# A change to a kernel

A Trainium2 kernel in Tile. Each change is traced through the code before it is run; then its result is given, and at the end why.

## The inputs

From the reference program:

~~~python
D_MODEL = 2048
BATCH = 1
SEQ = 256
DEPTH = 2
SGU_CHUNK = 128
SGU_GROUPS = 8
SGU_HEAD = 128
SGU_WIDTH = SGU_GROUPS * SGU_HEAD
MLA_HEADS = 8
MLA_Q_RANK = 512
MLA_KV_RANK = 512
MLA_NOPE = 128
MLA_ROPE = 64
MLA_V = 128
ROPE_THETA = 10000.0
ATTN_BLOCK = 128
HYB_IN = 2 * SGU_WIDTH + MLA_Q_RANK + MLA_KV_RANK + MLA_ROPE
HYB_MIX = SGU_WIDTH + MLA_HEADS * MLA_V
SSM_INNER = 2 * D_MODEL
SSM_HEAD_DIM = 64
SSM_HEADS = SSM_INNER // SSM_HEAD_DIM
SSM_GROUPS = 8
SSM_STATE = 128
SSM_CONV = 5
SSM_CHUNK = 256
SSM_CONV_CH = SSM_INNER + 2 * SSM_GROUPS * SSM_STATE
SSM_IN = SSM_INNER + SSM_CONV_CH + 2 * SSM_HEADS
FFN_HIDDEN = 4 * D_MODEL
N_EVEN = (DEPTH + 1) // 2
N_ODD = DEPTH // 2
EPS = 1e-6
kernel_name = 'hybrid_gmlp_mla_mamba2_adaln_encoder'
_first_inputs = setup_inputs
~~~

The reference program's inputs, by name, type and shape:

~~~text
x: float32 [1, 256, 2048]
c: float32 [1, 2048]
positions: int32 [1, 256]
ada_w: float32 [2, 2048, 12288]
ada_b: float32 [2, 12288]
norm_mix_g: float32 [2, 2048]
norm_ffn_g: float32 [2, 2048]
ffn_w1: float32 [2, 2048, 8192]
ffn_w2: float32 [2, 8192, 2048]
hyb_w_in: float32 [1, 2048, 3136]
sgu_norm_g: float32 [1, 1024]
sgu_w: float32 [1, 8, 128, 128]
sgu_b: float32 [1, 8, 128]
mla_q_norm_g: float32 [1, 512]
mla_kv_norm_g: float32 [1, 512]
mla_w_uq: float32 [1, 512, 1536]
mla_w_ukv: float32 [1, 512, 2048]
hyb_w_out: float32 [1, 2048, 2048]
ssm_w_in: float32 [1, 2048, 10368]
ssm_conv_w: float32 [1, 5, 6144]
ssm_conv_b: float32 [1, 6144]
ssm_dt_bias: float32 [1, 2, 64]
ssm_a_log: float32 [1, 2, 64]
ssm_d: float32 [1, 64]
ssm_norm_g: float32 [1, 4096]
ssm_w_out: float32 [1, 4096, 2048]
final_norm_g: float32 [2048]
~~~

## The kernel

This version passes the check below. Parts that the changes do not touch are left out, as marked.

~~~python
import math
from contextlib import ExitStack
import concourse.bass as bass
import concourse.tile as tile
from concourse import mybir
from concourse._compat import with_exitstack
F32 = mybir.dt.float32
F32R = mybir.dt.float32r
I32 = mybir.dt.int32
AF = mybir.ActivationFunctionType
ALU = mybir.AluOpType
AX = mybir.AxisListType
P = 128
S = 256
D = 2048
HALF = D // 2
KT = D // P
EPS = 1e-6
HEADS = 8
SCALE = (128 + 64) ** -0.5
GELU_C = math.sqrt(2.0 / math.pi)
PC = {}
_o = 0
for _n, _w in (
    ("mix0", 16), ("mix1", 16), ("ffn0", 16), ("ffn1", 16), ("fin", 16),
    ("sgu", 8), ("qn", 4), ("kvn", 4), ("dtb", 1), ("alog", 1),
    ("cw", 240), ("cb", 48), ("d", 32), ("sn", 32), ("adab", 192),
):
    PC[_n] = (_o, _o + _w)
    _o += _w
NPRM = _o
CC = {"ident": (0, 128), "rot": (128, 256), "invf": (256, 257), "tf": (257, 769), "tb": (769, 1281)}
NCST = 1281
SH1, SC1, G1, SH2, SC2, G2 = range(6)
ON_PE = (0, G1)
BY_TILE = ((0, SC1), (0, SH1), *((l, j) for l in range(2) for j in (SC2, SH2, G2)))
@with_exitstack
def tile_trunk(
# ... lines 39 to 47 left out
    bs: bass.AP,
    ada: bass.AP,
    w_st: bass.AP,
    w_hyb: bass.AP,
# ... lines 52 to 56 left out
):
    nc = tc.nc
    keep = ctx.enter_context(tc.tile_pool(name="keep", bufs=1))
    acts = {"A": ctx.enter_context(tc.tile_pool(name="actA", bufs=16))}
    wp = ctx.enter_context(tc.tile_pool(name="wp", bufs=3))
    ev = ctx.enter_context(tc.tile_pool(name="ev", bufs=9))
    pso = ctx.enter_context(tc.tile_pool(name="pso", bufs=4, space=bass.MemoryType.PSUM))
    ps1 = ctx.enter_context(tc.tile_pool(name="ps1", bufs=1, space=bass.MemoryType.PSUM))
    psm = ctx.enter_context(tc.tile_pool(name="psm", bufs=3, space=bass.MemoryType.PSUM))
    dram = ctx.enter_context(tc.tile_pool(name="dram", bufs=1, space=bass.MemoryType.DRAM))
    def sc(dt=F32):
        return ev.tile([P, S], dt, name="s")
    def bank():
        return psm.tile([P, 2 * S], F32, name="m")
    def pair():
        return acts["B"].tile([P, 2, S], F32, name="B")
    def flat(a):
        return a.rearrange("p a t -> p (a t)")
    cT = keep.tile([P, KT], F32, name="cT")
    nc.sync.dma_start(cT, cT_d)
    cst = keep.tile([P, 257], F32, name="cst")
# ... lines 78 to 81 left out
    x = keep.tile([P, KT, S], F32, name="x")
    for i in range(4):
        nc.sync.dma_start(x[:, 4 * i:4 * i + 4, :], xT[:, 4 * i:4 * i + 4, :])
    prm = keep.tile([P, NPRM], F32, name="prm")
    nc.sync.dma_start(prm, prm_d)
    for l, j in BY_TILE:
        if j in (SC1, SC2):
            v = prm[:, PC["adab"][0] + (l * 6 + j) * KT:PC["adab"][0] + (l * 6 + j + 1) * KT]
            nc.vector.tensor_scalar(v, v, 1.0, None, op0=ALU.add)
    def pr(name, i=None, n=1):
        a, b = PC[name]
        return prm[:, a:b] if i is None else prm[:, a + i:a + i + n]
    avg = {}
    for n in (D, 512):
        avg[n] = keep.tile([P, P], F32, name=f"avg{n}")
        nc.vector.memset(avg[n], 1.0 / n)
    epsc = keep.tile([P, 2], F32, name="epsc")
# ... lines 99 to 101 left out
    nc.scalar.activation(condT := keep.tile([P, KT], F32, name="condT"), cT, AF.Tanh, scale=0.5)
    nc.vector.scalar_tensor_tensor(condT, condT, 1.0, cT, op0=ALU.add, op1=ALU.mult)
    nc.vector.tensor_scalar(condT, condT, 0.5, None, op0=ALU.mult)
    def spread_cond(pool):
        cond = pool.tile([P, D], F32, name="cond")
        nc.gpsimd.dma_start(cond, cr_d[0].partition_broadcast(P))
        for i in range(4):
            v = cond[:, i * 512:(i + 1) * 512]
            pc = bank()
            nc.scalar.activation(pc, v, AF.Tanh, scale=0.5)
            nc.vector.scalar_tensor_tensor(v, pc, 1.0, v, op0=ALU.add, op1=ALU.mult)
        return cond
# ... lines 114 to 118 left out
    def more(*pools):
        for name, r in rings.items():
            r[1:] = [(wp, 3)] + [(pool, n[name]) for pool, n in pools if n.get(name)]
        stream["look"] = sum(n for _, n in rings["whi"][1:]) - 1
    def slot(name, width, dt=F32):
        i, pools = rings[name][0], rings[name][1:]
        rings[name][0] += 1
        i %= sum(n for _, n in pools)
        for pool, n in pools:
            if i < n:
                return pool.tile([P, width], dt, name=name, bufs=n)
            i -= n
    more()
    def load(src):
        raw = slot("raw", D)
        nc.sync.dma_start(raw, src)
        return raw
    def next_half():
# ... lines 137 to 147 left out
        if not st["cur"]:
            ada_units()
    def chunk():
        stream["used"] += 1
        return 2 * stream["used"] - 2
    def cut(w, a, n):
        st = stream
        i = w + a // HALF
        while len(st["halves"]) <= i + st["look"] and (st["cur"] or st["next"] < len(st["src"])):
            next_half()
        hi, lo = st["halves"][i]
        a %= HALF
        return hi[:, a:a + n], lo[:, a:a + n]
    def mm(o, w, s, act, first, last, clear=True):
        if o.shape[-1] == S:
            hi, lo = cut(w, s * P, P)
            for n, (a, b) in enumerate(((hi, 0), (hi, 1), (lo, 0))):
                nc.tensor.matmul(
                    o, a, act[:, b, :], start=clear and first and n == 0, stop=last and n == 2,
                    skip_group_check=True,
                )
            return
        mm_hi(o, w, s, act, first)
        mm_lo(o, w, s, act, last)
    def mm_hi(o, w, s, act, first):
        nc.tensor.matmul(o, cut(w, s * P, P)[0], flat(act), start=first, stop=False, skip_group_check=True)
    def mm_lo(o, w, s, act, last):
        nc.tensor.matmul(
            o[:, :S], cut(w, s * P, P)[1], act[:, 0, :], start=False, stop=last, skip_group_check=True
        )
    def acc_tile():
        return pso.tile([P, 2 * S], F32, name="o")
    def spare_bank():
        return ps1.tile([P, 2 * S], F32, name="p1")
# ... lines 182 to 197 left out
    def gemm4(hl, n=None, spare=True, feed=None, hook=None, single=False):
        os = [spare_bank() if spare and m == 0 else acc_tile() for m in range(4)]
        if single:
            os = [o[:, :S] for o in os]
# ... lines 202 to 220 left out
    def gemm16(hl, feed):
        banks = [spare_bank()] + [acc_tile() for _ in range(4)] + [bank() for _ in range(3)]
        os = [b[:, i * S:(i + 1) * S] for b in banks for i in range(2)]
        for k in range(KT):
            feed(k)
            w = chunk()
            for m in range(16):
                mm(os[m], w, m, hl[k], k == 0, k == KT - 1, m % 2 == 0)
        return os
    def total(o, bias=None, scale=None, out=None):
        if o.shape[-1] == S:
            r = sc() if out is None else out
            if bias is not None:
                nc.scalar.activation(r, o, AF.Identity, bias=bias)
            elif scale is not None:
                nc.scalar.activation(r, o, AF.Copy, scale=scale)
            else:
                nc.scalar.copy(r, o)
            return r
        b = sc()
        if bias is not None:
            nc.scalar.activation(b, o[:, S:], AF.Identity, bias=bias)
        elif scale is not None:
            nc.scalar.activation(b, o[:, S:], AF.Copy, scale=scale)
        else:
            nc.scalar.copy(b, o[:, S:])
        r = sc() if out is None else out
        if scale is not None:
            nc.vector.scalar_tensor_tensor(r, o[:, :S], scale, b, op0=ALU.mult, op1=ALU.add)
        else:
            nc.vector.tensor_tensor(r, o[:, :S], b, op=ALU.add)
        return r
    def split_into(hl, a):
        nc.scalar.copy(hl[:, 0, :], a)
        nc.vector.tensor_tensor(hl[:, 1, :], a, hl[:, 0, :].bitcast(F32), op=ALU.subtract)
        return hl
    def split(a, tag, pool=None):
        return split_into((pool or acts[tag]).tile([P, 2, S], F32R, name=tag), a)
    mod = {(l, j): keep.tile([P, KT], F32, name=f"mod{l}{j}") for l in range(2) for j in range(6)}
    state = {"todo": [], "rate": 0.0, "due": 0.0, "cond": None, "row": None, "pin": 0, "hold": None}
    def ada_unit(l, j, t):
        m = mod[l, j]
        raw = load(ada[(l * 6 + j) * KT + t])
        if (l, j) == ON_PE and t < KT // 2:
            if t == 0:
                state["row"] = spare_bank()
            for i in range(4):
                nc.tensor.matmul(
                    state["row"][32 * i:32 * i + 1, :], condT[:, 2 * t + i // 2:2 * t + i // 2 + 1], raw[:, i * 512:(i + 1) * 512],
                    start=t == 0, stop=t == KT // 2 - 1, skip_group_check=True,
                )
            if t == KT // 2 - 1:
                rows = state["rows"]()
                nc.gpsimd.memset(rows, 0.0)
                for i in range(4):
                    nc.scalar.copy(flat(rows)[32 * i:32 * i + 1, :], state["row"][32 * i:32 * i + 1, :])
                pt = bank()
                for i in range(4):
                    nc.tensor.transpose(pt[:, i * P:(i + 1) * P], flat(rows)[:, i * P:(i + 1) * P], ident)
                v = m[:, 0:KT // 2].rearrange("p (r b) -> p b r", b=4)
                pv = pt.rearrange("p (b d r q) -> p b d r q", b=4, d=2, q=32)
                for d, other in enumerate((pr("adab", (l * 6 + j) * KT, KT // 2).rearrange("p (r b) -> p b r", b=4), v)):
                    nc.vector.tensor_tensor(v, pv[:, :, d, :, 0], other, op=ALU.add)
            return
        if state["hold"] is None:
            ada_sum(l, j, t, raw)
        else:
            state["hold"].append((l, j, t, raw))
    def ada_sum(l, j, t, raw):
        m = mod[l, j]
        ins = nc.vector.scalar_tensor_tensor(
            raw, raw, 0.5, state["cond"], op0=ALU.mult, op1=ALU.mult, accum_out=m[:, t:t + 1]
        )
        if state["pin"]:
            state["pin"] -= 1
            tc.keep_in_program_order(ins)
        if t == KT - 1 and (l, j) not in BY_TILE:
            t0 = KT // 2 if (l, j) == ON_PE else 0
            nc.vector.tensor_tensor(m[:, t0:], m[:, t0:], pr("adab", (l * 6 + j) * KT + t0, KT - t0), op=ALU.add)
    def ada_queue(js, over, skip=0):
        state["todo"] += js
        state["rate"] = len(state["todo"]) / over
        state["due"] = -skip * state["rate"]
    def ada_units():
        state["due"] += state["rate"]
        while state["due"] >= 1.0 and state["todo"]:
            state["due"] -= 1.0
            ada_unit(*state["todo"].pop(0))
    def ada_held():
        held, state["hold"] = state["hold"] or [], None
        for u in held:
            ada_sum(*u)
    def ada_flush():
        while state["todo"]:
            ada_unit(*state["todo"].pop(0))
    def units(*js):
        return [(l, j, t) for l, j in js for t in range(KT)]
    def gains(l, name, j):
        g = keep.tile([P, KT], F32, name=f"gs{l}{name}")
        nc.vector.scalar_tensor_tensor(g, mod[l, j], 1.0, pr(name), op0=ALU.add, op1=ALU.mult)
        return g
    def sumsq(a, acc, first):
        if first:
            nc.scalar.activation(acc, a, AF.Square)
            return
        sq = sc()
        nc.scalar.activation(sq, a, AF.Square)
        nc.vector.tensor_tensor(acc, acc, sq, op=ALU.add)
    def tables():
        tc.keep_in_program_order(nc.scalar.preload_act_table_set("natural_log_exp_and_others"))
    def rsqrts(rs, vs, eps):
        for r, v in zip(rs, vs):
            nc.scalar.activation(r, v, AF.Ln, bias=eps)
        for r in rs:
            nc.scalar.activation(r, r, AF.Exp, scale=-0.5)
        for r, v in zip(rs, vs):
            t = sc()[:, :r.shape[-1]]
            nc.vector.scalar_tensor_tensor(t, v, eps, r, op0=ALU.add, op1=ALU.mult)
            nc.vector.scalar_tensor_tensor(t, t, -0.5, r, op0=ALU.mult, op1=ALU.mult)
            nc.vector.scalar_tensor_tensor(r, t, 1.5, r, op0=ALU.add, op1=ALU.mult)
    def colmean(parts, n):
        ms = bank()[:, :S]
        for i, a in enumerate(parts):
            nc.tensor.matmul(ms, avg[n], a, start=i == 0, stop=i == len(parts) - 1, skip_group_check=True)
        return ms
    def rms(parts, n):
        r = ev.tile([P, S], F32, name="rstd", bufs=1)
        rsqrts([r], [colmean(parts, n)], eps1)
        return r
    def xstats():
        return keep.tile([P, 2, S], F32, name="xacc", tag="xacc", bufs=1)
    def xstat(acc, t):
        if t == KT - 1:
            tc.keep_in_program_order(nc.vector.tensor_tensor(acc[:, 1, :], x[:, t, :], x[:, t, :], op=ALU.mult))
        else:
            sumsq(x[:, t, :], acc[:, 0, :], t == 0)
    def h_tile(t, r, gs, sh, fast=False):
        n = sc()
        nc.vector.tensor_tensor(n, x[:, t, :], r, op=ALU.mult)
        h = acts["A"].tile([P, 2, S], F32R, name="A")
        if fast:
            nc.scalar.activation(h[:, 0, :], n, AF.Identity, bias=sh, scale=gs)
            nc.vector.tensor_scalar(n, n, gs, sh, op0=ALU.mult, op1=ALU.add)
            nc.vector.tensor_tensor(h[:, 1, :], n, h[:, 0, :].bitcast(F32), op=ALU.subtract)
            return h
        nc.scalar.activation(n, n, AF.Identity, bias=sh, scale=gs)
        return split_into(h, n)
    def feeder(acc, cols):
        r = rms([acc[:, 0, :], acc[:, 1, :]], D)
        state["pin"] = 3
        hl = []
        def feed(k):
            if k == 1:
                ada_held()
            while len(hl) < min(k + 4, KT):
                t = len(hl)
                hl.append(h_tile(t, r, *cols(t), t < 2))
        return hl, feed
    def need(l, j, t):
        if (l, j, t) in state["todo"]:
            state["todo"].remove((l, j, t))
            ada_unit(l, j, t)
    def bias(l, j, t):
        i = (l * 6 + j) * KT + t
        return pr("adab")[:, i:i + 1]
    def by_tile(l, name, jc, jh, t):
        need(l, jc, t)
        need(l, jh, t)
        gs, sh = mod[l, jc][:, t:t + 1], mod[l, jh][:, t:t + 1]
        nc.vector.scalar_tensor_tensor(gs, gs, bias(l, jc, t), pr(name, t), op0=ALU.add, op1=ALU.mult)
        nc.vector.tensor_tensor(sh, sh, bias(l, jh, t), op=ALU.add)
        return gs, sh
    def columns(gs, sh):
        return lambda t: (gs[:, t:t + 1], sh[:, t:t + 1])
    def add_x(t, o, g):
        for i in range(o.shape[-1] // S):
            nc.vector.scalar_tensor_tensor(
                x[:, t, :], o[:, i * S:(i + 1) * S], g[:, t:t + 1], x[:, t, :], op0=ALU.mult, op1=ALU.add
            )
    def ffn(l, hl, feed, acc, rest, over, then=None, extra=(), done=lambda: None):
        g2 = mod[l, G2]
        with ExitStack() as es:
            fp = es.enter_context(tc.tile_pool(name="fp", bufs=1))
            b2 = None
            more(*extra, (fp, dict(raw=1, whi=1, wlo=1)))
            for half in range(2):
                hid = []
                def f1(o):
                    t = total(o)
                    nc.vector.scalar_tensor_tensor(t, t, 0.0, t, op0=ALU.max, op1=ALU.mult)
                    hid.append(split(t, "B") if len(hid) < 16 else split(t, "B2", b2))
                os = []
                if half == 0:
# ... lines 414 to 416 left out
                    b2 = es.enter_context(tc.tile_pool(name="b2", reuse_waits="tile", bufs=16))
                    ada_queue(units((l, G2)) + rest, over)
                for o in os:
                    f1(o)
                for m in range(len(os), 32):
                    f1(gemm(hl))
                for m in range(KT):
                    if half == 0:
                        need(l, G2, m)
                        nc.vector.tensor_tensor(g2[:, m:m + 1], g2[:, m:m + 1], bias(l, G2, m), op=ALU.add)
                    if half == 1 and m == KT - 1:
                        tables()
                        more()
                    add_x(m, gemm(hid, half == 1 and m == KT - 1), g2)
                    if half == 1:
                        xstat(acc, m)
                        if then is not None:
                            then(m)
    def rotary(cos, sin, pi_):
# ... lines 436 to 441 left out
        nc.vector.tensor_scalar(k, k, magic, None, op0=ALU.subtract)
        rest, e = 2.0 * math.pi, 5
        for i in range(4):
            part = math.floor(rest * 2.0 ** e) / 2.0 ** e if i < 3 else rest
            nc.vector.scalar_tensor_tensor(ang, k, -part, ang, op0=ALU.mult, op1=ALU.add)
            rest -= part
            e += 8
        lim = 3.1415925
# ... lines 450 to 456 left out
    def start(cos, sin, first, pool):
        with tc.tile_pool(name="sp", reuse_waits="tile", bufs=1) as sp:
            more((pool, dict(raw=3)), (sp, dict(raw=4)))
            pairs = []
            for i in range(8):
                sq = sp.tile([P, 2, S], F32, name="sq", bufs=3) if i else sp.tile([P, 2, S], F32, name="sq0")
                nc.scalar.activation(sq, x[:, 2 * i:2 * i + 2, :], AF.Square)
                pairs.append(sq)
                if i:
                    nc.vector.tensor_tensor(pairs[0], pairs[0], sq, op=ALU.add)
            r = rms([pairs[0][:, 0, :], pairs[0][:, 1, :]], D)
            hl, h32 = [], []
            def feed(k):
                while len(hl) < min(k + 2, KT):
                    t = len(hl)
                    gs, sh = by_tile(0, "mix0", SC1, SH1, t)
                    n = sp.tile([P, S], F32, name="h32", bufs=4)
                    nc.vector.tensor_tensor(n, x[:, t, :], r, op=ALU.mult)
                    nc.scalar.activation(n, n, AF.Identity, bias=sh, scale=gs)
                    h32.append(n)
                    hl.append(split(n, "A"))
            pi_ = sp.tile([P, S], I32, name="pi", bufs=1)
            nc.gpsimd.dma_start(pi_, pos[0].partition_broadcast(P))
            ov = [[bank(), bank()], [bank(), spare_bank()]]
            oq = [o[:, i * S:(i + 1) * S] for o in [acc_tile() for _ in range(4)] for i in range(2)]
            for kt in range(KT):
                feed(kt)
                if kt == 4:
                    rotary(cos, sin, pi_)
                if kt == KT - 2:
                    state["todo"] = first
                    for _ in range(3):
                        ada_unit(*state["todo"].pop(0))
                w = load(w_st[kt])
                for ch in range(2):
                    for tt in range(2):
                        nc.tensor.matmul(
                            ov[tt][ch], h32[kt][:, tt * P:(tt + 1) * P], w[:, ch * 512:(ch + 1) * 512],
                            start=kt == 0, stop=kt == KT - 1, skip_group_check=True,
                        )
                if kt == KT - 1:
                    more((pool, dict(raw=3)))
                    for _ in range(3):
                        next_half()
                for m in range(8):
                    nc.tensor.matmul(
                        oq[m], w[:, (8 + m) * P:(9 + m) * P], h32[kt],
                        start=kt == 0 and m % 2 == 0, stop=kt == KT - 1, skip_group_check=True,
                    )
        return hl, ov, oq
    def hybrid(acc, pool):
        cos = pool.tile([P, S], F32, name="cos")
        sin = pool.tile([P, S], F32, name="sin")
        gate = units((0, G1))
        rest = [(0, j, t) for t in range(KT) for j in (SC2, SH2)]
        gate = [gate[i // 2 + 8 * (i % 2)] for i in range(16)]
        first, rest = rest[:3], rest[3:]
        while gate:
            first += gate[:2] + rest[:1]
            gate, rest = gate[2:], rest[1:]
        first += rest
        state["todo"] = units((0, SC1), (0, SH1))
        hl, ov, oq = start(cos, sin, first, pool)
        acts["B"] = ctx.enter_context(tc.tile_pool(name="actB", reuse_waits="tile", bufs=16))
        state["rate"] = 1.0
        with ExitStack() as es:
            hp = es.enter_context(tc.tile_pool(name="hp", reuse_waits="tile", bufs=1))
            ht = es.enter_context(tc.tile_pool(name="ht", reuse_waits="tile", bufs=2))
            g1 = mod[0, G1]
            def t512():
                return ht.tile([P, 2, S], F32, name="t512", bufs=3)
            state["rows"] = t512
            accq = hp.tile([P, S], F32, name="accq")
            acck = hp.tile([P, S], F32, name="acck")
            def latent(o, t, a, name):
                r = o
                sumsq(r, a, t == 0)
                hlt = acts["B"].tile([P, 2, S], F32R, name="B")
                g = pr(name, t)
                nc.scalar.activation(hlt[:, 0, :], r, AF.Copy, scale=g)
                nc.vector.scalar_tensor_tensor(
                    hlt[:, 1, :], r, g, hlt[:, 0, :].bitcast(F32), op0=ALU.mult, op1=ALU.subtract
                )
                return hlt
            qlat = [latent(oq[t], t, accq, "qn") for t in range(4)]
            klat = [latent(oq[4 + t], t, acck, "kvn") for t in range(4)]
            wst = [flat(pair()) for _ in range(2)]
            bst = [flat(pair()) for _ in range(2)]
            for i in range(2):
                nc.gpsimd.dma_start(wst[i], wsT[:, i * 512:(i + 1) * 512])
                nc.gpsimd.dma_start(bst[i], bs[i * 512:(i + 1) * 512].partition_broadcast(P))
            vg = [[flat(pair()) for _ in range(2)] for _ in range(2)]
            for tt in range(2):
                for ch in range(2):
                    nc.scalar.copy(vg[tt][ch], ov[tt][ch])
            def rope(dst, q):
                rq = bank()[:, :S]
                nc.tensor.matmul(rq, rot, q, start=True, stop=True)
                t = sc()
                nc.vector.tensor_tensor(t, rq, sin, op=ALU.mult)
                nc.vector.tensor_tensor(dst, q, cos, op=ALU.mult)
                nc.vector.tensor_tensor(dst, dst, t, op=ALU.add)
            def gelu2(dst, src, n):
                a = sc() if n == S else flat(t512())
                nc.scalar.activation(a, src, AF.Square, scale=math.sqrt(0.044715))
                nc.vector.scalar_tensor_tensor(a, a, 1.0, src, op0=ALU.add, op1=ALU.mult)
                nc.scalar.activation(a, a, AF.Tanh, scale=GELU_C)
                nc.vector.scalar_tensor_tensor(dst, a, 1.0, src, op0=ALU.add, op1=ALU.mult)
            mv = hp.tile([P, 2, 2], F32, name="mv")
            rv = hp.tile([P, 2], F32, name="rv")
            sts = [hp.tile([P, 2, 6], F32, name=f"st{tt}") for tt in range(2)]
            def v_gelu(tt, ch):
                gelu2(vg[tt][ch], vg[tt][ch], 512)
                nc.vector.bn_stats(sts[tt][:, ch, :], vg[tt][ch])
                if ch == 1:
                    nc.vector.bn_aggr(mv[:, tt, :], sts[tt])
            rq, rk = accq, acck
            rkc = hp.tile([P, 2], F32, name="rkc")
            def norms():
                pm = bank()
                nc.tensor.matmul(pm[:, 0:S], avg[512], accq, start=True, stop=True)
                nc.tensor.matmul(pm[:, S:], avg[512], acck, start=True, stop=True)
                pk = bank()
                for tt in range(2):
                    nc.tensor.matmul(
                        pk[:, tt:tt + 1], acck[:, tt * P:(tt + 1) * P], avg[512][:, 0:1], start=True, stop=True
                    )
                rsqrts([rq, rk, rkc], [pm[:, 0:S], pm[:, S:], pk[:, 0:2]], eps1)
                rsqrts([rv], [mv[:, :, 1]], epsc[:, 1:2])
            def v_norm(tt, ch):
                nc.vector.tensor_scalar(
                    vg[tt][ch], vg[tt][ch], mv[:, tt, 0:1], rv[:, tt:tt + 1], op0=ALU.subtract, op1=ALU.mult
                )
            ug = []
            for g in range(8):
# ... lines 592 to 596 left out
                t = hp.tile([P, S], F32, name=f"u{g}")
# ... lines 598 to 604 left out
            kAB = hp.tile([P, 2, S], F32, name="kAB")
# ... lines 606 to 610 left out
            def half_a():
                if not slots:
                    t = acts["A"].tile([P, 2, S], F32, name="A")
                    slots.extend([t[:, 0, :], t[:, 1, :]])
                return slots.pop(0)
            def low_rank(lat):
                w = chunk()
                for i in range(4):
                    o = acc_tile()
                    o = o[:, :S]
                    for kt in range(4):
                        hi, lo = cut(w, (i * 4 + kt) * P, P)
                        for n, (a, b) in enumerate(((hi, 0), (hi, 1), (lo, 0))):
                            nc.tensor.matmul(
                                o, a, lat[kt][:, b, :], start=kt == 0 and n == 0, stop=kt == 3 and n == 2,
                                skip_group_check=True,
                            )
                    yield o
            mixed = []
            def gate_tile(g):
# ... lines 631 to 637 left out
                nc.vector.scalar_tensor_tensor(
                    t.rearrange("p (a i) -> p a i", a=2), pm.rearrange("p (a i) -> p a i", a=2), pr("sgu", g),
                    bst[g // 4][:, s][:, None, :].to_broadcast([P, 2, P]), op0=ALU.mult, op1=ALU.add,
                )
                nc.vector.scalar_tensor_tensor(ug[g], t, 0.5, ug[g], op0=ALU.mult, op1=ALU.mult)
            state["rate"] = 0.4
            for j in range(3):
                for i, o in enumerate(low_rank(qlat)):
                    m = 4 * j + i
                    q = half_a()
                    if m < 8:
                        nc.vector.tensor_tensor(q, o, rq, op=ALU.mult)
                        qn.append(q)
                    else:
                        r = sc()
                        nc.vector.tensor_tensor(r, o, rq, op=ALU.mult)
                        rope(q, r)
                        qr.append(q)
            for j in range(2):
                for i, o in enumerate(low_rank(klat)):
                    q = half_a()
                    nc.vector.tensor_tensor(q, o, rk, op=ALU.mult)
# ... lines 660 to 662 left out
            for ch in range(2):
                w = chunk()
                ov = [acc_tile(), acc_tile()]
                for kt in range(4):
                    hi, lo = cut(w, kt * 512, 512)
                    for tt in range(2):
                        s = slice(tt * P, (tt + 1) * P)
                        for n, (a, b) in enumerate(((0, hi), (0, lo), (1, hi))):
                            nc.tensor.matmul(
                                ov[tt], klat[kt][:, a, s], b,
                                start=kt == 0 and n == 0, stop=kt == 3 and n == 2, skip_group_check=True,
                            )
                for tt in range(2):
                    va[tt, ch] = flat(acts["A"].tile([P, 2, S], F32, name="A"))
                    nc.scalar.activation(va[tt, ch], ov[tt], AF.Copy, scale=rkc[:, tt:tt + 1])
            mixed += [split(t, "B") for t in ug]
            def head_scores(h):
                s = bank()
                sv = s.rearrange("p (a t) -> p a t", a=2)
                for qt in range(2):
                    c = slice(qt * P, (qt + 1) * P)
                    nc.tensor.matmul(sv[:, qt, :], qn[h][:, c], kn[h], start=True, stop=False, skip_group_check=True)
                    nc.tensor.matmul(
                        sv[:, qt, :], qr[h // 2][:, c], kAB[:, h % 2, :], start=False, stop=True, skip_group_check=True
                    )
                mx = ht.tile([P, 2], F32, name="mx")
                nc.vector.tensor_reduce(mx, sv, axis=AX.X, op=ALU.max)
                nc.vector.tensor_scalar(mx, mx, -SCALE, None, op0=ALU.mult)
                p = t512()
                sm = ht.tile([P, 2], F32, name="sm")
                for qt in range(2):
                    nc.scalar.activation(
                        p[:, qt, :], sv[:, qt, :], AF.Exp, bias=mx[:, qt:qt + 1], scale=SCALE, accum_out=sm[:, qt:qt + 1]
                    )
                nc.vector.reciprocal(sm, sm)
                for qt in range(2):
                    nc.scalar.activation(p[:, qt, :], p[:, qt, :], AF.Copy, scale=sm[:, qt:qt + 1])
                return p
            def head_out(h, p):
                pt = bank().rearrange("p (a t) -> p a t", a=2)
                for qt in range(2):
                    for kt in range(2):
                        nc.tensor.transpose(pt[:, kt, qt * P:(qt + 1) * P], p[:, qt, kt * P:(kt + 1) * P], ident)
                ps = t512()
                nc.scalar.copy(ps, pt)
                o = bank()[:, :S]
                for kt in range(2):
                    nc.tensor.matmul(
                        o, va[kt, h // 4][:, (h % 4) * P:(h % 4 + 1) * P], ps[:, kt, :], start=kt == 0, stop=kt == 1
                    )
                mixed.append(split(o, "B"))
            ps = {}
            state["rate"] = 1.0
            for h in range(HEADS + 1):
                if h < HEADS:
                    ps[h] = head_scores(h)
                    ada_units()
                if h > 0:
                    head_out(h - 1, ps.pop(h - 1))
            state["rate"] = 0.75
            os = gemm4(mixed, spare=False, single=True)
            for m in range(KT):
                if m == KT - 1:
                    tables()
                if m == 13:
                    state["hold"] = []
                add_x(m, os[m] if m < 4 else gemm(mixed, True), g1)
                xstat(acc, m)
    def mamba(hl, feed):
        y2 = [None] * 32
        with ExitStack() as es:
            mp = es.enter_context(tc.tile_pool(name="mp", reuse_waits="tile", bufs=1))
            mt = es.enter_context(tc.tile_pool(name="mt", reuse_waits="tile", bufs=2))
            more((mp, dict(whi=1, wlo=1)))
            tri = [pair() for _ in range(2)]
            for d in range(2):
                nc.gpsimd.dma_start(flat(tri[d]), cst_d[:, 257 + d * 512:769 + d * 512])
            hcw = mp.tile([P, 240], F32, name="hcw")
            nc.scalar.mul(hcw, pr("cw"), 0.5)
            hcb = mp.tile([P, 48], F32, name="hcb")
            nc.scalar.mul(hcb, pr("cb"), 0.5)
            xps = [mp.tile([P, S + 4], F32, name=f"xp{i}") for i in range(3)]
            for xp in xps:
                nc.gpsimd.memset(xp, 0.0)
            cnt = [0]
            def conv_silu(o, ch, dst):
                xp = xps[cnt[0] % 3]
                cnt[0] += 1
                total(o, out=xp[:, 2:2 + S])
                v = sc()
                nc.scalar.activation(
                    v, xp[:, 0:S], AF.Identity, bias=hcb[:, ch:ch + 1], scale=hcw[:, ch * 5:ch * 5 + 1]
                )
                for i in range(1, 5):
# ... lines 757 to 762 left out
            cumD = dram.tile([P, S], F32, name="cumD")
            dtT = mp.tile([P, 2, P], F32, name="dtT")
            cumT = mp.tile([P, 2, P], F32, name="cumT")
            def decay(o):
                dx = total(o, bias=pr("dtb"))
                e, s, s2, q = sc(), sc(), sc(), sc()
                both = pair()
# ... lines 770 to 781 left out
                ea = mt.tile([P, 1], F32, name="ea", bufs=1)
                nc.scalar.activation(ea, pr("alog"), AF.Exp)
                nc.vector.tensor_scalar(dA, dt, ea, -1.0, op0=ALU.mult, op1=ALU.mult)
                return dt, dA
            def sums(dt, dA):
                pt = bank()
                for i, src in enumerate((dt, dA)):
                    for tt in range(2):
                        nc.tensor.transpose(
# ... lines 791 to 807 left out
            def turn(cum):
                pn = bank()
                for tt in range(2):
                    nc.tensor.transpose(pn[:, tt * P:(tt + 1) * P], cum[:, tt * P:(tt + 1) * P], ident)
                nc.scalar.copy(flat(cumT), pn[:, :S])
            later = []
            step = [0]
            def after(n, fn, *a):
                later.append((step[0] + n, fn, a))
            def tick(n):
                step[0] = n
                due = [t for t in later if t[0] <= n]
                later[:] = [t for t in later if t[0] > n]
                for _, fn, a in due:
                    fn(*a)
            ysqs = []
            class Group:
                def __init__(self, g):
                    self.g = g
                    self.xs = [None] * 4
                    self.zt = [None] * 4
                    self.ws = {}
                    self.cu = [None] * 4
                    n = 10 * g
                    plan = [(3, self.products)] + [(5 + t, self.x_tokens, t) for t in range(4)]
                    plan += [(9 + t, self.y_tile, t) for t in range(4)]
                    plan += [(i if g else max(i, 5), self.weights, k // 2, k % 2) for k, i in enumerate((5, 6, 7, 8, 9, 10, 10, 11))]
                    plan += [(i, self.load_cu, t) for t, i in enumerate((3, 4, 7, 9))]
                    later.extend((n + i, fn, a) for i, fn, *a in plan)
                def load_cu(self, t):
                    h0 = self.g * 8 + t * 2
                    self.cu[t] = mt.tile([P, 2, 2, S], F32, name="cu", bufs=2)
                    nc.gpsimd.dma_start(
                        self.cu[t], cumD.rearrange("(d h) t -> d h t", d=2)[:, h0:h0 + 2, :].partition_broadcast(P)
                    )
                def b_tile(self, o):
                    self.bT = mt.tile([P, S], F32, name="bT", bufs=1)
                    conv_silu(o, 32 + self.g, self.bT)
                def c_tile(self, o):
                    self.cT = mt.tile([P, S], F32, name="cT", bufs=1)
                    conv_silu(o, 40 + self.g, self.cT)
                def products(self):
# ... lines 850 to 854 left out
                    cb = self.cb = mt.tile([P, 2, 384], F32, name="cb", bufs=1)
                    nc.scalar.copy(cb[:, 0, 0:256], pc[:, 0:256])
                    nc.scalar.copy(cb[:, 1, 128:384], pc[:, 256:512])
                    def side(dst, src, sign):
                        nc.gpsimd.affine_select(
                            dst, src, pattern=[[sign, P]], compare_op=ALU.is_ge, fill=0.0, base=0,
                            channel_multiplier=-sign,
                        )
# ... lines 863 to 866 left out
                def x_tile(self, t, o):
                    xt = self.xs[t] = mt.tile([P, S], F32, name="xs", bufs=4)
                    conv_silu(o, self.g * 4 + t, xt)
                def x_tokens(self, t):
                    if t == 0:
                        self.xT = mt.tile([P, 2, 512], F32, name="xT", bufs=1)
                    px = bank()
                    for tt in range(2):
                        nc.tensor.transpose(px[:, tt * P:(tt + 1) * P], self.xs[t][:, tt * P:(tt + 1) * P], ident)
                    nc.scalar.copy(
                        self.xT[:, :, t * P:(t + 1) * P], px[:, :S].rearrange("p (a q) -> p a q", a=2)
                    )
                def weights(self, t, hh):
                    h = self.g * 8 + t * 2 + hh
                    w = self.ws[t, hh] = mt.tile([P, 2, 384], F32, name="ww", bufs=4)
                    for tt in range(2):
                        fi = slice(0, 256) if tt == 0 else slice(128, 256)
                        bi = slice(0, 128) if tt == 0 else slice(0, 256)
                        nf = fi.stop - fi.start
                        nc.scalar.activation(
# ... lines 887 to 892 left out
                    nc.scalar.activation(w, w, AF.Exp, scale=-1.0)
                    for tt, cut_ in enumerate((256, 128)):
                        for d, (c0, c1) in enumerate(((0, cut_), (cut_, 384))):
                            nc.vector.scalar_tensor_tensor(
                                w[:, tt, c0:c1], w[:, tt, c0:c1], dtT[:, tt, d * 64 + h:d * 64 + h + 1],
                                self.cb[:, tt, c0:c1], op0=ALU.mult, op1=ALU.mult,
                            )
                    nc.vector.tensor_tensor(w[:, :, 0:P], w[:, :, 0:P], w[:, :, 256:384], op=ALU.add)
                def z_tile(self, t, o):
                    z = total(o, scale=0.5)
                    zt = self.zt[t] = mt.tile([P, S], F32, name="zt", bufs=3)
                    nc.scalar.activation(zt, z, AF.Tanh)
                    nc.vector.scalar_tensor_tensor(zt, zt, 1.0, z, op0=ALU.add, op1=ALU.mult)
                def y_tile(self, t):
                    j = self.g * 4 + t
                    py = spare_bank()
                    for n, (tt, i0, i1, w0) in enumerate(((0, 0, 256, 0), (1, 128, 256, 0), (1, 0, 128, 128))):
                        for hh in range(2):
                            c0 = t * P + hh * 64
                            nc.tensor.matmul(
                                py[hh * 64:(hh + 1) * 64, i0:i1], self.xT[:, tt, c0:c0 + 64],
                                self.ws[t, hh][:, tt, w0:w0 + i1 - i0], start=n == 0, stop=n == 2, skip_group_check=True,
                            )
# ... lines 916 to 918 left out
                    nc.vector.scalar_tensor_tensor(
                        y, self.xs[t], pr("d", j), py[:, :S], op0=ALU.mult, op1=ALU.add
                    )
                    nc.vector.tensor_tensor(y, y, self.zt[t], op=ALU.mult)
                    if t == 0:
                        ysqs.append(mt.tile([P, S], F32, name="ysq", bufs=4))
# ... lines 925 to 930 left out
                def norms(g0):
                    m = bank()
                    ms = [m[:, n * S:(n + 1) * S] for n in range(2)]
                    for n in range(2):
                        nc.tensor.matmul(ms[n], avg[512], ysqs[g0 + n], start=True, stop=True)
                    rsqrts(ysqs[g0:g0 + 2], ms, eps1)
                @staticmethod
                def scale_y(j):
                    nc.vector.scalar_tensor_tensor(
                        y2[j], y2[j], pr("sn", j), ysqs[j // 4], op0=ALU.mult, op1=ALU.mult
                    )
            os = gemm4(hl, KT, feed=feed, single=True)
            dt, dA = decay(os[0])
            for g in range(8):
                gr = Group(g)
                tiles_ = [gr.b_tile, gr.c_tile] + [lambda o, t=t: gr.x_tile(t, o) for t in range(4)]
                tiles_ += [lambda o, t=t: gr.z_tile(t, o) for t in range(4)]
                for i, fn in enumerate(tiles_):
                    if g == 7 and i == 8:
                        more()
                    o = os[1 + i] if g == 0 and i < 3 else gemm(hl, True)
                    if g == 0 and i == 2:
                        cum = sums(dt, dA)
                    if g == 0 and i == 5:
                        turn(cum)
                    if g > 0 or i >= 4:
# ... lines 957 to 962 left out
            Group.norms(6)
        def rest(k):
            j = 16 + k
            if j < 32:
                if j >= 24:
                    Group.scale_y(j)
                ya.append(split(y2[j], "B") if j < 31 else split_into(last, y2[j]))
        return ya, rest
    def mamba_out(ya, rest, acc, pool):
        with tc.tile_pool(name="op", reuse_waits="tile", bufs=1) as op:
            def hook(k):
                rest(k)
                if k == 6:
                    more((op, dict(raw=2)))
            os = gemm4(ya, 32, hook=hook)
            for m in range(KT):
# ... lines 979 to 981 left out
                if m == KT - 1:
                    tables()
                    more()
                add_x(m, os[m] if m < 4 else gemm(ya, m == KT - 1), mod[1, G1])
                xstat(acc, m)
            ada_flush()
    acc = xstats()
    last = keep.tile([P, 2, S], F32R, name="last")
    with tc.tile_pool(name="c1", bufs=1, side="right") as c1:
        state["cond"] = spread_cond(c1)
        cx_stack = ExitStack()
        cx = cx_stack.enter_context(tc.tile_pool(name="cx", bufs=1, reuse_waits="tile", side="right"))
# ... lines 994 to 996 left out
        acc = xstats()
        ffn(0, hl, feed, acc, units((1, SC1), (1, SH1), (1, G1), (1, SC2)), 108, extra=((cx, dict(raw=3)),), done=cx_stack.close)
        ada_flush()
    hl, feed = feeder(acc, columns(gains(1, "mix1", SC1), mod[1, SH1]))
    acc = xstats()
    ya, rest = mamba(hl, feed)
    c2 = ctx.enter_context(tc.tile_pool(name="c2", reuse_waits="tile", bufs=1))
    mamba_out(ya, rest, acc, c2)
    hl, feed = feeder(acc, lambda t: by_tile(1, "ffn1", SC2, SH2, t))
    acc = xstats()
    ffn(1, hl, feed, acc, [], 30, lambda m: nc.scalar.activation(x[:, m, :], x[:, m, :], AF.Copy, scale=pr("fin", m)))
    r = rms([acc[:, 0, :], acc[:, 1, :]], D)
    for i, j in ((0, 1), (1, 4), (4, 8), (8, 12), (12, 16)):
# ... lines 1010 to 1012 left out
_ORDER = ["xT", "cT", "cr", "pos", "prm", "cst", "wsT", "bs", "ada", "w_st", "w_hyb", "w_f1", "w_f2", "w_ssm", "w_so"]
def _layout(inp):
    import numpy as np
    f32 = np.float32
    inp = {k: np.asarray(v) for k, v in inp.items()}
    def cols(v):
        return np.asarray(v).reshape(-1, P).T
    def tiles(w):
        k, n = w.shape
        return w.reshape(k // P, P, n // P, P).transpose(2, 1, 0, 3)
    def first4(w):
        t = tiles(w[:, :512])
        t = t.reshape(4, P, -1, 4, P)
        return t.transpose(2, 1, 3, 0, 4).reshape(-1, P, KT * P)
    def first16(w):
        return w[:, :D].reshape(-1, P, D)
    def wide(w):
        k = w.shape[0]
        return w.reshape(k // 512, 4, P, 512).transpose(0, 2, 1, 3).reshape(k // 512, P, D)
    def deep(w):
        t = tiles(w)
        n = t.shape[0]
        return t.reshape(n, P, 2, KT * P).transpose(0, 2, 1, 3).reshape(2 * n, P, KT * P)
    flat = lambda t: t.reshape(t.shape[0], P, -1)
    a = {}
    a["xT"] = inp["x"][0].T.reshape(KT, P, S).transpose(1, 0, 2)
    a["cT"] = cols(inp["c"])
    a["cr"] = inp["c"]
    a["pos"] = inp["positions"]
    wc = inp["ssm_conv_w"][0]
    parts = [
        cols(inp["norm_mix_g"][0]), cols(inp["norm_mix_g"][1]), cols(inp["norm_ffn_g"][0]), cols(inp["norm_ffn_g"][1]),
        cols(inp["final_norm_g"]), cols(inp["sgu_norm_g"][0]), cols(inp["mla_q_norm_g"][0]), cols(inp["mla_kv_norm_g"][0]),
        cols(inp["ssm_dt_bias"][0].reshape(-1)), cols(inp["ssm_a_log"][0].reshape(-1)),
        wc.T.reshape(48, P, 5).transpose(1, 0, 2).reshape(P, 240), cols(inp["ssm_conv_b"][0]),
        cols(np.repeat(inp["ssm_d"][0], 64)), cols(inp["ssm_norm_g"][0]), cols(inp["ada_b"].reshape(-1)),
    ]
    a["prm"] = np.concatenate(parts, axis=1)
    rot = np.zeros((P, P), f32)
    for m in range(P):
        if m % 64 < 32:
            rot[m + 32, m] = -1.0
        else:
            rot[m - 32, m] = 1.0
    half = 32
    invf = (10000.0 ** (-np.arange(half) / half)).astype(f32)
    i = np.arange(S)
    tf = np.concatenate([(np.arange(P)[:, None] + P * t <= i[None, :]) for t in range(2)], axis=1).astype(f32)
    tb = np.concatenate([(np.arange(P)[:, None] + P * t >= i[None, :]) for t in range(2)], axis=1).astype(f32)
    a["cst"] = np.concatenate([np.eye(P, dtype=f32), rot, np.tile(invf, 4)[:, None], tf, tb], axis=1)
    a["wsT"] = inp["sgu_w"][0].transpose(2, 0, 1).reshape(P, 8 * P)
    a["bs"] = inp["sgu_b"][0].reshape(-1)
    ada = inp["ada_w"].transpose(0, 2, 1).reshape(192, P, D).copy()
    l, j = ON_PE
    ada[(l * 6 + j) * KT:(l * 6 + j) * KT + KT // 2] = (
        inp["ada_w"][l][:, j * D:j * D + D // 2].reshape(KT // 2, 2, P, D // 2).transpose(0, 2, 1, 3).reshape(KT // 2, P, D)
    )
    a["ada"] = ada
    w = inp["hyb_w_in"][0]
    u, v, q, kv, kp = np.split(w, [1024, 2048, 2560, 3072], axis=1)
    uq = inp["mla_w_uq"][0].reshape(512, HEADS, 192)
    uq = np.concatenate([uq[:, :, :128].reshape(512, -1), uq[:, :, 128:].reshape(512, -1)], axis=1)
    ukv = inp["mla_w_ukv"][0].reshape(512, HEADS, 256)
    def small(wm):
        t = tiles(wm)
        return t.reshape(t.shape[0] // 4, 4, P, 4, P).transpose(0, 2, 1, 3, 4).reshape(-1, P, D)
    wo = inp["hyb_w_out"][0]
    uv = ukv[:, :, 128:].reshape(512, 1024)
    a["w_st"] = np.concatenate([v.reshape(KT, P, 1024), q.reshape(KT, P, 512), kv.reshape(KT, P, 512)], axis=2)
    a["w_hyb"] = np.concatenate([
        flat(tiles(u)), flat(tiles(np.concatenate([kp, kp], axis=1))),
        small(uq), small(ukv[:, :, :128].reshape(512, 1024)), wide(uv[:, :512]), wide(uv[:, 512:]),
        first4(wo), flat(tiles(wo[:, 512:])),
    ])
    a["w_f1"] = np.stack([
        np.concatenate([first16(w1), flat(tiles(w1[:, D:]))]) for w1 in inp["ffn_w1"]
    ])
    a["w_f2"] = np.stack([
        np.concatenate([deep(w2[i * 2 * D:(i + 1) * 2 * D]) for i in range(2)]) for w2 in inp["ffn_w2"]
    ])
    w = inp["ssm_w_in"][0]
    z, xs, bm, cm, dt = np.split(w, [4096, 8192, 9216, 10240], axis=1)
    order = []
    for g in range(8):
        order += [bm[:, g * P:(g + 1) * P], cm[:, g * P:(g + 1) * P], xs[:, g * 512:(g + 1) * 512], z[:, g * 512:(g + 1) * 512]]
    w = np.concatenate([dt] + order, axis=1)
    a["w_ssm"] = np.concatenate([first4(w), flat(tiles(w[:, 512:]))])
    wo = inp["ssm_w_out"][0]
    a["w_so"] = np.concatenate([first4(wo), deep(wo[:, 512:])])
    return a
def kernel(**inputs):
    import numpy as _np
    import concourse.bacc as _bacc
    from concourse.bass_utils import run_bass_kernel_spmd as _run
# ... lines 1107 to 1109 left out
    for name in _ORDER:
        a = _np.ascontiguousarray(laid[name])
        arrays[f"in_{name}_dram"] = a
        args.append(nc.dram_tensor(f"in_{name}_dram", a.shape, mybir.dt.from_np(a.dtype), kind="ExternalInput").ap())
    args.append(nc.dram_tensor("out_0_dram", (P, KT, S), F32, kind="ExternalOutput").ap())
# ... lines 1115 to 1117 left out
    got = r.results[0]["out_0_dram"]
    return _np.ascontiguousarray(_np.asarray(got).reshape(P, KT, S).transpose(2, 1, 0).reshape(S, D))[None]
~~~

## The check

Each version is built for the chip and then run in the instruction-level simulator with its race detector on. The run must end, and the outputs must be finite and agree with the reference within bounds. A version can fail by a data race, a semaphore race, a deadlock, NaN or inf, wrong values, a read of memory that it has not written, or a refusal by the build. The simulator fills memory that was never written with NaN and refuses most reads of bytes that still belong to an earlier tile. Tile gives a tile its slot at its first write; tiles of one tag take their slots in the order in which the code first writes them, while other ready work may be reordered; a deadlock over slots is found when the kernel is built.

## Change 1, to the kernel above

~~~diff
--- before.py
+++ after.py
@@ -261,7 +261,8 @@
     def ada_unit(l, j, t):
         m = mod[l, j]
         raw = load(ada[(l * 6 + j) * KT + t])
-        if (l, j) == ON_PE and t < KT // 2:
+        if (l, j) == ON_PE:
+            half, t = divmod(t, KT // 2)
             if t == 0:
                 state["row"] = spare_bank()
             for i in range(4):
@@ -277,9 +278,10 @@
                 pt = bank()
                 for i in range(4):
                     nc.tensor.transpose(pt[:, i * P:(i + 1) * P], flat(rows)[:, i * P:(i + 1) * P], ident)
-                v = m[:, 0:KT // 2].rearrange("p (r b) -> p b r", b=4)
+                t0 = half * (KT // 2)
+                v = m[:, t0:t0 + KT // 2].rearrange("p (r b) -> p b r", b=4)
                 pv = pt.rearrange("p (b d r q) -> p b d r q", b=4, d=2, q=32)
-                for d, other in enumerate((pr("adab", (l * 6 + j) * KT, KT // 2).rearrange("p (r b) -> p b r", b=4), v)):
+                for d, other in enumerate((pr("adab", (l * 6 + j) * KT + t0, KT // 2).rearrange("p (r b) -> p b r", b=4), v)):
                     nc.vector.tensor_tensor(v, pv[:, :, d, :, 0], other, op=ALU.add)
             return
         if state["hold"] is None:
@@ -295,8 +297,7 @@
             state["pin"] -= 1
             tc.keep_in_program_order(ins)
         if t == KT - 1 and (l, j) not in BY_TILE:
-            t0 = KT // 2 if (l, j) == ON_PE else 0
-            nc.vector.tensor_tensor(m[:, t0:], m[:, t0:], pr("adab", (l * 6 + j) * KT + t0, KT - t0), op=ALU.add)
+            nc.vector.tensor_tensor(m, m, pr("adab", (l * 6 + j) * KT, KT), op=ALU.add)
     def ada_queue(js, over, skip=0):
         state["todo"] += js
         state["rate"] = len(state["todo"]) / over
@@ -509,11 +510,11 @@
         sin = pool.tile([P, S], F32, name="sin")
         gate = units((0, G1))
         rest = [(0, j, t) for t in range(KT) for j in (SC2, SH2)]
-        gate = [gate[i // 2 + 8 * (i % 2)] for i in range(16)]
+        gate, late = gate[:8], gate[8:]
         first, rest = rest[:3], rest[3:]
         while gate:
-            first += gate[:2] + rest[:1]
-            gate, rest = gate[2:], rest[1:]
+            first += gate[:1] + rest[:2]
+            gate, rest = gate[1:], rest[2:]
         first += rest
         state["todo"] = units((0, SC1), (0, SH1))
         hl, ov, oq = start(cos, sin, first, pool)
@@ -712,11 +713,11 @@
                     )
                 mixed.append(split(o, "B"))
             ps = {}
-            state["rate"] = 1.0
+            state["rate"] = 0.0
             for h in range(HEADS + 1):
                 if h < HEADS:
                     ps[h] = head_scores(h)
-                    ada_units()
+                    ada_unit(*late[h])
                 if h > 0:
                     head_out(h - 1, ps.pop(h - 1))
             state["rate"] = 0.75
@@ -1064,9 +1065,11 @@
     a["bs"] = inp["sgu_b"][0].reshape(-1)
     ada = inp["ada_w"].transpose(0, 2, 1).reshape(192, P, D).copy()
     l, j = ON_PE
-    ada[(l * 6 + j) * KT:(l * 6 + j) * KT + KT // 2] = (
-        inp["ada_w"][l][:, j * D:j * D + D // 2].reshape(KT // 2, 2, P, D // 2).transpose(0, 2, 1, 3).reshape(KT // 2, P, D)
-    )
+    for half in range(2):
+        a0, c0 = (l * 6 + j) * KT + half * (KT // 2), j * D + half * (D // 2)
+        ada[a0:a0 + KT // 2] = (
+            inp["ada_w"][l][:, c0:c0 + D // 2].reshape(KT // 2, 2, P, D // 2).transpose(0, 2, 1, 3).reshape(KT // 2, P, D)
+        )
     a["ada"] = ada
     w = inp["hyb_w_in"][0]
     u, v, q, kv, kp = np.split(w, [1024, 2048, 2560, 3072], axis=1)
~~~

### Trace

1. The diff, hunk by hunk.
 - `ada_unit`: every unit of (0,G1) takes the PE path; `half, t = divmod(t, KT // 2)`; touches `state["row"]` (tag p1, one slot), `condT`, `raw`.
 - Transposed result goes to `m[:, t0:t0 + 8]`, with bias columns offset by `t0`.
 - `ada_sum`: the closing bias add covers all of `m`.
 - `hybrid`: G1 units 0..7 stay in `first`, 8..15 become `late`; two `rest` units per gate unit.
 - Head loop: rate 0.0, and `ada_unit(*late[h])` replaces `ada_units()`.
 - `_layout`: both halves of the (0,G1) columns are laid out for the PE.

2. Layout and matmul. For half 1, `c0 = j*D + 1024`, and block t holds raw[p, d*1024+c] = W[(2t+d)*128+p, c0+c]. Matmul i takes `condT` column 2t + i//2 and raw columns 512i..512i+511, so d = i//2 and the column half is i%2. At t = 0 the columns are 0 and 1; at t = 3 they are 6 and 7; at t = 7 they are 14 and 15. All 16 are covered for each half. Each output is [1, 512] fp32 at partition 32i, one bank. `load` uses the original t before the divmod, so units 8..15 read rows a0 = 8..15. Consistent.

3. Transpose and bias. Transpose i gives pt[p, 128i+q'] = rows[q', 128i+p]. Row 64d+32r lands in `(b d r q)` at q = 0, and the target column is r*4+b, which is chunk column r*512+b*128+p. With t0 = 8 this writes columns 8..15, with bias `pr("adab", 16*2+8, 8)`. Each VectorE add has one PSUM input and one SBUF input, legal by the Trainium skill's page on PSUM, which allows at most one PSUM tensor input. `ada_sum` no longer sees (0,G1), so `m, m` there is only for other pairs. Closed.

4. Head-loop slots. Do `rows` and `pt` in unit 15 (h = 7) deadlock? t512 has three slots; first writes run p6, ps5, p7, rows, ps6. `ps5` ends with its matmuls, and `rows` ends with four transposes that wait on no later t512 tile. `pt` is one of three psm banks, taken after s7, and is released by two VectorE adds. Nothing printed closes a cycle.

5. Is one `state["row"]` enough for two halves? Both halves store their bank in the same entry, and half 1 replaces it at h = 0. This is sound only if unit 7 has run before `late[0]`. So the queue must be counted.

6. Position of the gate units. `first` is 3 rest units, then eight trips of (gate, rest, rest). Gate t sits at index 3 + 3t: t = 0 at 3, t = 3 at 12, t = 4 at 15, t = 7 at 24. Unit 7 has run once 25 entries are popped.

7. Pops before the heads. `start` pops three explicitly. The other visible source is the end of `next_half`, `if not st["cur"]: ada_units()`, once per source block of two halves (each HALF = 1024 wide). `look` is 3 - 1 = 2, since neither `more` entry there gives whi, so a cut of half i leaves len = i + 3.
 - In `start` three halves are made with rate 0.0: block 0 completes, no pop.
 - At rate 1.0 the u blocks (8) and the kp block (1) are consumed, blocks 0..8. The last cut is half 17, len 20, so blocks 1..9 complete: 9 pops.
 - At rate 0.4 the uq (3), nope (2) and uv (2) blocks are consumed, blocks 9..15. The last cut is half 31, len 34, so blocks 10..16 complete. `due` goes 0.4, 0.8, 1.2 (pop, 0.2), 0.6, 1.0 (pop, 0), 0.4, 0.8: 2 pops.
 Total 3 + 9 + 2 = 14, indices 0..13. Only gate units 0..3 have run.

8. Could left-out lines add pops? The bodies of the u loop, `gate_tile` and part of `next_half` are not printed. The count can be tested on the version before the change: its head loop adds 8 pops, and `gemm4(mixed, ...)` completes blocks 17..20 at 0.75 with 0.8 carried: 3.8, so 3 pops. That gives 25, exactly index 24, where PE unit 7 also sat then. So the old schedule finishes the PE half just before `add_x(0, ...)`, and the count is consistent with no hidden pops. For the changed version to be saved, 11 hidden pops would be needed before the heads; no printed line supplies them.

9. The head loop after the change. `state["rate"] = 0.0`, no `ada_units()`, and the head functions make no `cut`. No queue pop occurs. `late[0]` has t = 0 after the divmod, so `state["row"] = spare_bank()` drops the half-filled bank of units 0..3. `late[7]` evacuates the new bank and writes G1 columns 8..15 correctly.

10. After the heads. Rate 0.75, `due` 0.8: `gemm4` gives 3 pops, indices 14, 15, 16. Index 15 is gate unit 4, whose matmul has start False and goes into the bank of half 1. Popped total is 17; unit 7 at index 24 has not run. Its `if t == KT // 2 - 1` block is the only writer of G1 columns 0..7 now.

11. The read. `add_x(0, os[0], g1)` takes `g[:, 0:1]`, with `g1 = mod[0, G1]` in the `keep` pool. Columns 0..7 have no earlier write: the memset is on `rows`, not on `m`, and the old accumulate path never covered them either. Tile orders accesses the code traces; a write traced later does not come before this read. The same holds for `add_x(1)` to `add_x(7)`.

12. When would unit 7 run? Eleven pops are needed: 0.8 + 0.75n >= 11 gives n = 14, block 30, well after columns 0..7 were read. Even then its sum would mix half 1's accumulated rows with units 4..7 and lack units 0..3, so its value would be wrong too.

13. Weighing. The layout, transpose and slot use hold. The fault is the queue: eight pops of the old head loop are gone, so the first half of G1 is unfinished when its gate is used. First met is the read of G1 columns 0..7 that nothing has written, on every schedule; unit 7's evacuation of the mixed bank comes later. The forecast is a read of unwritten memory, with the left-out lines as the remaining doubt.

Verdict before the run: it reads memory that it has not written, or goes out of bounds (chance of passing: 10 in 100).

### Result

The version read memory that it had not written, or went out of bounds.

~~~text
RuntimeError: Attempt to read data for sbuf tensor mod02_105 (id: 16) accessed memory that's uninitialized
~~~

## Trying a fix

Steps 6 to 11 found it: mod02 is mod[0, G1], whose columns 0..7 only unit 7 writes, at index 24 against 14 pops. A repair can finish unit 7 before late[0]; reordering `first` keeps the PE path, the shared bank and the head loop.

~~~diff
--- before.py
+++ after.py
@@ -514,6 +514,6 @@
         first, rest = rest[:3], rest[3:]
         while gate:
-            first += gate[:1] + rest[:2]
-            gate, rest = gate[1:], rest[2:]
+            first += gate[:3] + rest[:1]
+            gate, rest = gate[3:], rest[1:]
         first += rest
         state["todo"] = units((0, SC1), (0, SH1))
~~~

Gate units now sit at indices 3, 4, 5, 7, 8, 9, 11 and 12, so 13 of the 14 pops suffice, before `late[0]` takes the bank. The slack is one pop. Unit 7 now takes a t512 tile and a psm bank during the third uq block, where earlier users have already been traced to their end. The number of SC2 and SH2 units popped in total is unchanged. Left-out lines remain the main doubt. Chance of passing: 84 in 100.

The patched version passed the check.

The run confirms that unit 7 ends before the head loop and before G1 is read; it does not measure the count of 14, which rests partly on left-out lines of `next_half`, and the patched version was not run on a chip. The patch cures the fault by order alone and gives up only the change's spacing of one gate unit to two others. A forced drain of the first half just before `late[0]` would be another place, free of the count.

## Why change 1 failed

The deciding rule, from the code, is that a tile's columns need a write traced before the read; Tile orders what is traced and does not fetch a later write. Before the change, by the count of step 8, the head loop's eight `ada_units()` calls and three more pops in `gemm4(mixed, ...)` drained the queue just far enough for `add_x(0, ...)`, with no slack. A chip would likely be harmed too: no code fills these bytes first, so it would multiply by whatever they hold.

The trace in hindsight. The forecast was right. Steps 6, 7 and 9 to 11 decided it. One detail of step 2 is wrong: for half 1 `a0` is 2·16 + 8 = 40, so units 8..15 read rows 40 to 47 of `ada`, and 8..15 are only the offsets within G1; the match of layout and load that it claims still holds. Recounted: 3 + 3·7 = 24, 3 + 9 + 2 = 14, 24 + 1 − 14 = 11, and 0.8 + 0.75·14 = 11.3 all hold. Steps 7, 8 and 10 rest in part on left-out lines of `next_half` and `gemm4`; step 8's agreement with the old schedule does not prove the count, since a version that passes shows only that there were enough pops, not that there were no more. The result settles that any hidden pops were too few to finish unit 7 before the read. The second fault, half 1's bank mixed with units 4 to 7, is absent from the patched version, since unit 7 at index 12 ends the first half before `late[0]`.

To carry over. When a change removes calls that drain a work queue, or moves items within it, and an item of the queue is the only writer of some columns of a tile, count the pops up to the first read of those columns and compare with that item's index. Check likewise that one shared accumulator entry is finished before the next group replaces it.
